# A change to a kernel

A Trainium2 kernel in Tile. Each change is traced through the code before it is run; then its result is given, and at the end why.

## The inputs

From the reference program:

~~~python
D_MODEL = 1024
BATCH = 1
SEQ = 256
DEPTH = 2
DEC_BATCH = 1
DEC_SEQ = 32
PAST_LEN = 512
CHUNK = 64
N_MIXERS = 2
N_A_LAYERS = (DEPTH + 1) // 2
N_B_LAYERS = DEPTH // 2
LRU_WIDTH = D_MODEL
LRU_HEADS = 8
LRU_BLOCK = LRU_WIDTH // LRU_HEADS
LRU_CONV_WIDTH = 4
LRU_C = 8.0
CF_CONV_WIDTH = 31
PEER_HEADS = 8
PEER_NKEYS = 128
PEER_NEXPERTS = PEER_NKEYS * PEER_NKEYS
PEER_DK = 256
PEER_TOPK = 16
PEER_BLOCK = 256
EPS = 1e-6
kernel_name = "hybrid_rglru_conformer_peer_stream"
_first_inputs = setup_inputs
_narrow_inputs = setup_inputs
~~~

The reference program's inputs, by name, type and shape:

~~~text
x_prompt: float32 [1, 256, 1024]
x_sample: float32 [1, 32, 1024]
c_prompt: float32 [1, 1024]
c_sample: float32 [1, 1024]
state_lru_h: float32 [1, 1, 1024]
state_lru_conv: float32 [1, 1, 3, 1024]
state_dwconv: float32 [1, 1, 30, 1024]
ada_w: float32 [2, 1024, 6144]
ada_b: float32 [2, 6144]
norm_mix: float32 [2, 1024]
norm_ffn: float32 [2, 1024]
norm_final: float32 [1024]
lru_w_in: float32 [1, 1024, 2048]
lru_b_in: float32 [1, 2048]
lru_conv_w: float32 [1, 4, 1024]
lru_conv_b: float32 [1, 1024]
lru_gate_a_w: float32 [1, 8, 128, 128]
lru_gate_a_b: float32 [1, 1024]
lru_gate_x_w: float32 [1, 8, 128, 128]
lru_gate_x_b: float32 [1, 1024]
lru_lambda: float32 [1, 1024]
lru_w_out: float32 [1, 1024, 1024]
lru_b_out: float32 [1, 1024]
cf_w_pw1: float32 [1, 1024, 2048]
cf_b_pw1: float32 [1, 2048]
cf_dw_w: float32 [1, 31, 1024]
cf_dw_b: float32 [1, 1024]
cf_ln_g: float32 [1, 1024]
cf_ln_b: float32 [1, 1024]
cf_w_pw2: float32 [1, 1024, 1024]
cf_b_pw2: float32 [1, 1024]
peer_w_q: float32 [2, 1024, 2048]
peer_k1: float32 [2, 128, 128]
peer_k2: float32 [2, 128, 128]
peer_u: float32 [2, 16384, 1024]
peer_v: float32 [2, 16384, 1024]
~~~

## The kernel

This version passes the check below. Parts that the changes do not touch are left out, as marked.

~~~python
import math
from contextlib import ExitStack
import concourse.bass as bass
import concourse.tile as tile
from concourse import mybir
from concourse.masks import make_identity
from concourse._compat import with_exitstack
F32 = mybir.dt.float32
F32R = mybir.dt.float32r
F16 = mybir.dt.float16
BF16 = mybir.dt.bfloat16
I32 = mybir.dt.int32
U32 = mybir.dt.uint32
AF = mybir.ActivationFunctionType
ALU = mybir.AluOpType
AX = mybir.AxisListType
PSUM = bass.MemoryType.PSUM
DRAM = bass.MemoryType.DRAM
P = 128
D = 1024
C = 8
NP = 256
NS = 32
T = NP + NS
NE = 16384
NKEY = 128
HEADS = 8
TOPK = 16
ET = NE // P
EPS = 1e-6
LRU_C = 8.0
CW = 31
NEG = -3.0e38
RUN = [TOPK // (i + 1) for i in range(TOPK)]
OFF = [sum(RUN[:i]) for i in range(TOPK)]
NCAND = sum(RUN)
BIG = ET * NP
@with_exitstack
def trunk_kernel(ctx: ExitStack, tc: tile.TileContext, I: dict, O: list):
    nc = tc.nc
    ctx.enter_context(tc.manual_schedule())
    V, S, G, TE = nc.vector, nc.scalar, nc.gpsimd, nc.tensor
    const = ctx.enter_context(tc.tile_pool(name="const", bufs=1))
    bigp = ctx.enter_context(tc.tile_pool(name="bigp", bufs=1))
    strm = ctx.enter_context(tc.tile_pool(name="strm", bufs=2))
    work = ctx.enter_context(tc.tile_pool(name="work", bufs=2))
    psA = ctx.enter_context(tc.tile_pool(name="psA", bufs=4, space=PSUM))
    psB = ctx.enter_context(tc.tile_pool(name="psB", bufs=4, space=PSUM))
    drp = ctx.enter_context(tc.tile_pool(name="drp", bufs=1, space=DRAM))
    big = bigp.tile([P, BIG], F32, name="big")
    rnd = [bigp.tile([P, C * T], F32R, name=f"rnd{i}") for i in range(2)]
    NSCR = 3840
    scr = bigp.tile([P, NSCR], F32, name="scr")
    xsave = drp.tile([P, C * T], F32, name="xsave")
    hsave = drp.tile([P, D], F32, name="hsave")
    def bview(off, n):
        return big[:, off:off + n]
    def bank(acc=False):
        if acc:
            return psA.tile([P, 512], F32, tag="acc", name="acc")
        return psB.tile([P, 512], F32, tag="b", name="b")
    ident = const.tile([P, P], F32, name="ident")
    make_identity(nc, ident)
    ones = const.tile([P, P], F32, name="ones")
    V.memset(ones, 1.0 / D)
    eps = const.tile([P, 1], F32, name="eps")
    dummy = const.tile([P, 1], F32, name="dummy")
# ... lines 68 to 75 stand in the diff
    dmask = const.tile([P, 32], F32, name="dmask")
    V.tensor_tensor(dmask, ident[:, 0:32], ident[:, 32:64], op=ALU.add)
    V.tensor_tensor(dmask, dmask, ident[:, 64:96], op=ALU.add)
    V.tensor_tensor(dmask, dmask, ident[:, 96:128], op=ALU.add)
    vec_items = []
    vcol = {}
    def vec(name, ap, rows):
        vcol[name] = sum(r for _, _, r in vec_items)
        vec_items.append((name, ap, rows))
    def flat(name):
        ap = I[name]
        return ap.rearrange(" ".join("abcdef"[:len(ap.shape)]) + " -> (" + " ".join("abcdef"[:len(ap.shape)]) + ")")
    def fvec(name, lo=0, n=None, key=None):
        ap = flat(name)
        n = ap.shape[0] if n is None else n
        vec(key or name, ap[lo:lo + n].rearrange("(r p) -> r p", p=P), n // P)
    fvec("c_prompt")
    fvec("c_sample")
    fvec("norm_mix")
    fvec("ada_b")
    for n in ("lru_b_in", "lru_conv_w", "lru_conv_b", "lru_gate_a_b", "lru_gate_x_b", "lru_lambda", "lru_b_out",
              "state_lru_h", "state_lru_conv", "norm_ffn", "norm_final", "cf_b_pw1", "cf_dw_b", "cf_ln_g", "cf_ln_b",
              "cf_b_pw2"):
        fvec(n)
    nrows = sum(r for _, _, r in vec_items)
    nvt = -(-nrows // P)
    vecT = const.tile([P, nvt * P], F32, name="vecT")
    vec_rows = {}
    def load_vec(b, eng):
        rt = vec_rows[b] = scr[:, 2048 + b * P:2048 + (b + 1) * P]
        if nrows < (b + 1) * P:
            V.memset(rt, 0.0)
        r0 = 0
        for name, ap, rows in vec_items:
            lo, hi = max(r0, b * P), min(r0 + rows, (b + 1) * P)
            if lo < hi:
                eng.dma_start(rt[lo - b * P:hi - b * P], ap[lo - r0:hi - r0])
            r0 += rows
    def finish_vec(b):
        pt = bank()
        TE.transpose(pt[:, :P], vec_rows[b], ident)
        V.tensor_copy(vecT[:, b * P:(b + 1) * P], pt[:, :P])
    def vc(name, j=0, n=1):
        return vecT[:, vcol[name] + j:vcol[name] + j + n]
    GRP = ((0, 0, NP), (1, NP, T))
    def v8(off, w=T):
        return bview(off, C * w).rearrange("p (c t) -> p c t", c=C)
    class Item:
        def __init__(self, load, pe, prep=None, split=None, post=None, pre=None, tpe=2.9, use=(0, 0, 0),
                     ring=("raw", 3, 0)):
            self.load, self.pe, self.prep, self.split, self.post, self.pre = load, pe, prep, split, post, pre
            self.tpe, self.use = tpe, use
            self.ring = ring
            self.lead, self.extra = [], []
            self.ahead = 0
# ... lines 131 to 145 left out
    def run_threads(n):
        started = {}
        for th in list(threads):
            if th.group is not None:
# ... lines 150 to 153 left out
            while th.pos < len(th.ops):
# ... lines 155 to 162 left out
                if eng == "Q":
# ... lines 164 to 173 left out
                hop = op[3] if len(op) > 3 else (0 if eng == th.last or th.last is None else 1)
# ... lines 175 to 186 left out
            if th.pos == len(th.ops):
                threads.remove(th)
                if th.group is not None:
# ... lines 190 to 202 left out
    def run_stream():
        N = len(items)
        rings, first = {}, {}
        for k, main in enumerate(items):
# ... lines 207 to 213 left out
        def stage(k, what):
# ... lines 215 to 217 left out
            if what != "pe":
                for e in it.lead:
                    f = getattr(e, what)
                    if f is not None:
# ... lines 222 to 235 left out
            if f is not None:
                f()
            last = "prep" if it.prep is not None else "split" if it.split is not None else "pe"
            if what == last:
                load_next(it.ring)
            for e in it.extra:
                f = getattr(e, what)
                if f is not None:
# ... lines 244 to 281 left out
    def split_w(src, pool_lo=False):
        hi = strm.tile([P, 1024], F32R, tag="hi", name="hi", bufs=3)
        lo = strm.tile([P, 1024], F32R, tag="lo", name="lo", bufs=2)
        S.copy(hi, src)
        (G if pool_lo else V).tensor_tensor(lo, src, hi.bitcast(F32), op=ALU.subtract)
        return hi, lo
    def mm3(ps, w, a, n, start=True, stop=True, chunks_first=False):
        def group(wi, c):
            def f():
                for ai in (0, 1) if wi == 0 else (0,):
                    TE.matmul(ps, w[wi][:, c * P:(c + 1) * P], a[ai][:, c, :n], start=(start and wi == c == ai == 0),
# ... lines 293 to 301 left out
        st = {}
# ... lines 303 to 321 left out
    scT = const.tile([P, C, 32], F32, name="scT")
    V.memset(scT, 0.0)
    adaT = [const.tile([P, 2, 48], F32, name=f"adaT{l}") for l in range(2)]
# ... lines 325 to 327 left out
    def ada_unit(l, u, ring, pre=None, now=False):
        st = {}
        out = []
        for k in range(C):
# ... lines 332 to 335 left out
            def pe(k=k):
                if k == 0:
                    st["ps"] = bank(True)
                for j in range(2):
                    g = k % 2 * 2 + j
                    TE.matmul(st["ps"][32 * g:32 * g + 32, :], scT[:, k, :], st[k][:, j * 512:(j + 1) * 512],
                              start=(k < 2), stop=(k >= C - 2))
            out.append(Item(load, pe, tpe=0.5, ring=(ring[0], len(ring[1]), ring[2]), pre=pre if k == 0 else None))
        def tr(m):
            def f():
                TE.transpose(st["ps"][:, m * P:(m + 1) * P], st["row", m % 2], ident)
            return f
        def cp(m):
            def f():
                row = st["row", m % 2] = work.tile([P, P], F32, tag="vrow", name="arow")
                S.copy(row, st["ps"][:, m * P:(m + 1) * P])
            return f
        def fin():
            src = st["ps"].rearrange("p (m r h w) -> p r h m w", m=4, r=2, h=2)
            b = vc("ada_b", l * 48 + u * 8, 8).rearrange("p (h m) -> p h m", h=2)
            for g in range(2):
                dst = adaT[l][:, g, u * 8:(u + 1) * 8].rearrange("p (h m) -> p h m", h=2)
                V.tensor_tensor(dst, src[:, 0, :, :, g], b, op=ALU.add)
                V.tensor_tensor(dst, src[:, 1, :, :, g], dst, op=ALU.add)
        def post():
            if now:
                row = scr[:, 0:512]
                V.tensor_copy(row, st["ps"])
                for m in range(4):
                    TE.transpose(st["ps"][:, m * P:(m + 1) * P], row[:, m * P:(m + 1) * P], ident)
# ... lines 366 to 376 left out
    def sq_mm(ps, src8, sq8, c):
        S.activation(sq8[:, c, :], src8[:, c, :], AF.Square)
        TE.matmul(ps[:, :T], ones, sq8[:, c, :], start=(c == 0), stop=(c == C - 1))
    def sqrt_ahead():
        S.activation(dummy, eps, AF.Sqrt)
    def rstd_of(ps, between=None):
        r = scr[:, 1536:1536 + T]
        S.activation(r, ps[:, :T], AF.Sqrt, bias=eps)
        if between is not None:
# ... lines 386 to 389 left out
        ps = bank()
# ... lines 391 to 393 left out
    modA = const.tile([P, 2, C], F32, name="modA")
    def mod_scale(l, gname, sc):
        for g, lo, hi in GRP:
            V.scalar_tensor_tensor(modA[:, g], ada8(l, g, sc), 1.0, vc(gname, l * C, C), op0=ALU.add, op1=ALU.mult)
    def sample_mod(l, x8, r, out8, sh, lo=NP):
        bc = [P, C, NS]
        o = out8[:, :, lo:lo + NS]
        G.tensor_tensor(o, x8[:, :, NP:T], r.unsqueeze(1).to_broadcast(bc), op=ALU.mult)
        G.tensor_tensor(o, o, modA[:, 1].unsqueeze(2).to_broadcast(bc), op=ALU.mult)
        G.tensor_tensor(o, o, ada8(l, 1, sh).unsqueeze(2).to_broadcast(bc), op=ALU.add)
    def split_hi(src8, c, lo=0, hi=T):
        S.copy(rnd8[0][:, c, lo:hi], src8[:, c, lo:hi])
    def split_lo(src8, c, lo=0, hi=T):
        V.tensor_tensor(rnd8[1][:, c, lo:hi], src8[:, c, lo:hi], rnd8[0][:, c, lo:hi].bitcast(F32), op=ALU.subtract)
# ... lines 408 to 412 left out
    def shifted(h8, b8, bs):
        hs_ = h8[:, :, NP:T]
        def hi(c):
            S.activation(rnd8[0][:, c, :NP], h8[:, c, :NP], AF.Identity, bias=b8[:, c:c + 1])
        def lo(c):
            V.scalar_tensor_tensor(rnd8[1][:, c, :NP], h8[:, c, :NP], b8[:, c:c + 1],
                                   rnd8[0][:, c, :NP].bitcast(F32), op0=ALU.add, op1=ALU.subtract)
        def sample():
            V.tensor_tensor(hs_, hs_, bs.unsqueeze(2).to_broadcast([P, C, NS]), op=ALU.add)
            S.copy(rnd8[0][:, :, NP:T], hs_)
            V.tensor_tensor(rnd8[1][:, :, NP:T], hs_, rnd8[0][:, :, NP:T].bitcast(F32), op=ALU.subtract)
        return hi, lo, sample
    def to_blocks(fn, dst8, src8, c, lo, hi):
        q, bh = c // 2, c % 2
        for b4 in range(4):
            i0 = slice(32 * b4, 32 * b4 + 32)
            fn(dst8[32 * q:32 * q + 32, 4 * bh + b4, lo:hi], src8[i0, c, lo:hi], b4, i0)
    shp = const.tile([P, 2, C], F32, name="shp")
    def residual(l, x8, tmp8, xm8, ps, c, which, bname, stat):
        for g, lo, hi in GRP:
            V.tensor_scalar(tmp8[:, c, lo:hi], ps[:, lo:hi], vc(bname, c), ada(l, g, which, c),
                            op0=ALU.add, op1=ALU.mult)
        V.tensor_tensor(x8[:, c, :], x8[:, c, :], tmp8[:, c, :], op=ALU.add)
        def mm():
            if c == 0:
                stat["ps"] = bank(True)
            TE.matmul(stat["ps"][:, :T], ones, tmp8[:, c, :], start=(c == 0), stop=(c == C - 1))
        def xm(par):
            def one(dst, src, b4, i0):
                if b4 % 2 != par:
                    return
                q = c // 2
                if c % 2:
                    G.tensor_tensor(xm8[32 * q:32 * q + 32, b4::4, NP:T], x8[i0, c - 1:c + 1, NP:T],
                                    modA[i0, 1, c - 1:c + 1].unsqueeze(2).to_broadcast([32, 2, NS]), op=ALU.mult)
                if par:
                    V.tensor_scalar(dst, src, modA[i0, 0, c:c + 1], None, op0=ALU.mult)
                else:
                    S.activation(dst, src, AF.Copy, scale=modA[i0, 0, c:c + 1])
            return lambda: to_blocks(one, xm8, x8, c, 0, NP)
        threads.append(Thread([("S", 0.35, lambda: S.activation(tmp8[:, c, :], x8[:, c, :], AF.Square), 0),
                               ("P", 0.5, mm)]))
        threads.append(Thread([("S", 0.7, xm(0), 1), ("V", 0.7, xm(1))]))
        if c == C - 2:
            sqrt_ahead()
        if c == C - 2:
            for q in range(4):
                for b4 in range(4):
                    G.tensor_copy(shp[32 * q:32 * q + 32, :, b4::4],
                                  adaT[l][32 * b4:32 * b4 + 32, :, 24 + 2 * q:26 + 2 * q])
    def rows_out(n, *parts):
        ops = []
        for i in range(0, len(parts), 2):
            two = parts[i:i + 2]
            cols = [scr[:, 3400 + k * n:3400 + (k + 1) * n] for k in range(len(two))]
            s = {}
            def fill(two=two, cols=cols):
                for (f, _), c in zip(two, cols):
                    f(c)
            def tr(s=s, cols=cols):
                s["pt"] = bank()
                for k, c in enumerate(cols):
                    TE.transpose(s["pt"][:n, k * P:(k + 1) * P], c, ident)
            def out(i=i, s=s, two=two):
                for k, (_, dst_list) in enumerate(two):
                    ot = scr[:, 640 + (i + k) * P:640 + (i + k + 1) * P]
                    V.tensor_copy(ot[:n], s["pt"][:n, k * P:(k + 1) * P])
                    for r0, r1, dst in dst_list:
# ... lines 481 to 490 stand in the diff
    smx = work.tile([P, 2 * HEADS + 2], F32, name="smx", bufs=1)
    gz = big.rearrange("p (i t) -> p i t", t=NP)
    HK = HEADS * TOPK
# ... lines 494 to 500 stand in the diff
            pt = {}
            def load():
                for i, n in enumerate(("peer_k1", "peer_k2")):
                    nc.sync.dma_start(kr[i], I[n][l])
            def tr():
                pt[0] = bank()
                for i in range(2):
                    TE.transpose(pt[0][:, i * P:(i + 1) * P], kr[i], ident)
            return Thread([("D", 0, load), ("P", 0.2, tr, 4),
                           ("V", 0.3, lambda: V.tensor_copy(kT.rearrange("p n k -> p (n k)"), pt[0][:, :2 * P]))])
        st["keys"] = keys
        def begin():
            r = rstd_of(st["ps"], out[1].split if out[1].late else None)
            hs_ = hp8[:, :, NP:T]
            G.tensor_tensor(hs_, hs_, r[:, NP:T].unsqueeze(1).to_broadcast([P, C, NS]), op=ALU.mult)
            hi, lo, sample = shifted(hp8, shp[:, 0], shp[:, 1])
            staggered((0, lambda b: (G if b in (4, 6) else V).tensor_tensor(hp8[:, b, :NP], hp8[:, b, :NP], r[:, :NP], op=ALU.mult)),
                      (1, hi), (2, lo))
            sample()
            sample_mod(l, x8, r[:, NP:T], hT8, 3)
            nc.sync.dma_start(xsave.rearrange("p (c t) -> p c t", c=C), x8)
            hs = rep8[1]
            def rep():
                V.tensor_copy(rep8[0], hT8[:, :, NP:T].unsqueeze(2).to_broadcast([P, C, 4, NS]))
            def tr(half):
                def f():
                    pt = st["hp", half] = bank()
                    for c in range(4):
                        TE.transpose(pt[:, c * P:(c + 1) * P], rep8[0][:, half * 4 + c].rearrange("p a t -> p (a t)"),
                                     ident)
                return f
            def ev(half):
                def f():
                    S.copy(hs[:, half * 512:(half + 1) * 512], st["hp", half])
                    if half == 1:
                        nc.sync.dma_start(hsave, hs)
                return f
            threads.append(Thread([("V", 1.1, rep), ("P", 0.6, tr(0)), ("S", 0.5, ev(0)), ("P", 0.6, tr(1)),
                                   ("S", 0.5, ev(1))]))
        def hk(o, n, dt=None):
            a = scr[:, o:o + n]
            return (a if dt is None else a.bitcast(dt)).rearrange("p (h k) -> p h k", k=TOPK)
        NH = 2 * HEADS + 2
        NA = NH * TOPK
        vals = [hk(i * NA, NA) for i in range(2)]
        idxs = [hk((2 + i) * NA, NA, U32) for i in range(2)]
        idxf = [hk((2 + i) * NA, NA) for i in range(2)]
        ssc = scr[:, 2240:2752].rearrange("p (i h k) -> p i h k", i=2, h=2)
        def top16(*lst):
            for v_, i_, s_ in lst:
                V.max(v_[:, 0:8], s_)
            for v_, i_, s_ in lst:
                V.max_index(i_[:, 0:8], v_[:, 0:8], s_)
            for v_, i_, s_ in lst:
# ... lines 555 to 559 left out
        def wq_post(h, half):
            def post(ps):
                k = 2 * h + half
                q = scr[:, 1152 + half * T:1152 + (half + 1) * T]
                sc = scr[:, 1728 + half * 256:1728 + half * 256 + 256].rearrange("p (a k) -> p a k", a=2)
                S.copy(q, ps[:, :T])
                def scores():
                    pt = st["sc", k] = bank()
                    for tt in range(2):
                        TE.matmul(pt[:, tt * P:(tt + 1) * P], q[:, tt * P:(tt + 1) * P], kT[:, half],
# ... lines 570 to 573 left out
                    o = (half * 2 + h % 2) * P
                    TE.matmul(st["ss"][32 * j:32 * j + 32, o:o + P], q[:, NP:T], kT[:, half], start=True, stop=True)
                def ev():
                    S.copy(sc.rearrange("p a k -> p (a k)"), st.pop(("sc", k))[:, :2 * P])
                def top():
                    top16(*[(vals[half][:, tt * HEADS + h], idxs[half][:, tt * HEADS + h], sc[:, tt])
                            for tt in range(2)])
                ops = [("P", 0.7, scores), ("S", 0.35, ev), ("V", 1.4, top)]
# ... lines 582 to 590 left out
        def select_ops():
            o = 4 * NA
            cand = scr[:, o:o + NH * NCAND].rearrange("p (h k) -> p h k", h=NH)
# ... lines 594 to 601 left out
            hh = (slice(0, NH // 2), slice(NH // 2, NH))
# ... lines 603 to 606 left out
            for i in range(8):
                add("G", 0.2 + NH * RUN[i] * 0.0024,
                    lambda i=i: G.tensor_tensor(cand[:, :, OFF[i]:OFF[i] + RUN[i]], v2[:, :, :RUN[i]],
                                                v1[:, :, i:i + 1].to_broadcast([P, NH, RUN[i]]), op=ALU.add))
            add("G", 0.55, lambda: G.tensor_tensor(cand[:, :, OFF[8]:], v1[:, :, 8:],
                                                   v2[:, :, 0:1].to_broadcast([P, NH, 8]), op=ALU.add))
            for h in range(0, NH, 2):
                add("V", 1.3, lambda h=h: top16(*[(sv[:, k], ci[:, k], cand[:, k]) for k in (h, h + 1)]))
            def conv():
                for a in hh:
                    V.tensor_copy(pos[:, a], ci[:, a])
                    V.tensor_copy(smx[:, a], sv[:, a, 0])
                for a in hh:
                    V.tensor_tensor(sv[:, a], sv[:, a], smx[:, a].unsqueeze(2).to_broadcast(bc), op=ALU.subtract)
            add("V", 1.1, conv)
            add("S", 0.5, lambda: S.activation(sv, sv, AF.Exp), 1)
            def start1():
                for a in hh:
                    V.tensor_copy(k1[:, a], idxs[0][:, a])
                for a in hh:
                    V.tensor_copy(k2[:, a], idxs[1][:, a])
                for a in hh:
                    V.scalar_tensor_tensor(k1[:, a], k1[:, a], 64.0, offs.unsqueeze(1).to_broadcast(bc),
                                           op0=ALU.mult, op1=ALU.add)
                for a in hh:
                    V.tensor_tensor(dl[:, a, 1:], k1[:, a, 1:], k1[:, a, :15], op=ALU.subtract)
                for a in hh:
                    V.tensor_copy(i1[:, a], k1[:, a, 0:1].to_broadcast(bc))
            def steps(dst, lims):
                def f():
                    for r, lim in lims:
                        for a in hh:
                            V.scalar_tensor_tensor(tmp[:, a], pos[:, a], float(lim),
                                                   dl[:, a, r:r + 1].to_broadcast(bc), op0=ALU.is_ge, op1=ALU.mult)
                        for a in hh:
                            V.tensor_tensor(dst[:, a], dst[:, a], tmp[:, a], op=ALU.add)
                return f
            add("V", 2.1, start1, 0)
            for r in range(1, TOPK, 2):
                add("V", 1.75, steps(i1, [(k, OFF[k]) for k in range(r, min(r + 2, TOPK))]), 0)
            def soft():
                V.tensor_reduce(smx, sv, axis=AX.X, op=ALU.add)
                V.reciprocal(smx, smx)
                for a in hh:
                    V.tensor_tensor(sv[:, a], sv[:, a], smx[:, a].unsqueeze(2).to_broadcast(bc), op=ALU.mult)
            add("V", 1.2, soft, 0)
            def ints():
                for a in hh:
                    V.tensor_copy(ia[:, a], i1[:, a])
                for a in hh:
                    V.tensor_scalar(ib[:, a], ia[:, a], 63, None, op0=ALU.bitwise_and)
                for a in hh:
                    V.tensor_scalar(ia[:, a], ia[:, a], 6, None, op0=ALU.arith_shift_right)
                for a in hh:
                    V.tensor_copy(tmp[:, a], ib[:, a])
            def start2():
                for a in hh:
                    V.tensor_copy(i1[:, a], ia[:, a])
                for a in hh:
                    V.tensor_tensor(pos[:, a], pos[:, a], tmp[:, a], op=ALU.subtract)
                for a in hh:
                    V.tensor_tensor(dl[:, a, 1:], k2[:, a, 1:], k2[:, a, :15], op=ALU.subtract)
                for a in hh:
                    V.tensor_copy(i2[:, a], k2[:, a, 0:1].to_broadcast(bc))
            add("V", 1.7, ints, 0)
# ... lines 672 to 678 stand in the diff
                    for n, a in enumerate((i1, i2, sv)):
                        TE.transpose(pt[:, n * P:(n + 1) * P],
                                     a[:, tt * HEADS:(tt + 1) * HEADS].rearrange("p h k -> p (h k)"), ident)
                return f
            def ev(tt):
                def f():
                    pt = st.pop(("slot", tt))
                    S.copy(sidx[:, :, tt * P:(tt + 1) * P], pt[:, :2 * P].rearrange("p (n t) -> p n t", n=2))
# ... lines 687 to 697 stand in the diff
                f = lambda a: a[:, 2 * HEADS:].rearrange("p h k -> p (h k)")
                V.scalar_tensor_tensor(f(i2), f(i1), float(NKEY), f(i2), op0=ALU.mult, op1=ALU.add)
                V.tensor_copy(gsel, f(sv))
                V.tensor_scalar(eidx, f(i2), float(l * NE), None, op0=ALU.add)
                st["sel"] = True
                start_gates()
            ops += [("P", 0.5, tr(0)), ("P", 0.5, tr(1)), ("S", 0.7, ev(0)), ("S", 0.7, ev(1)), ("V", 2.0, parts),
                    ("V", 0.4, fin, 0)]
            return ops
# ... lines 707 to 735 stand in the diff
                assert st["nt"] == t0
                src = s["ps"].rearrange("p (t i) -> p i t", t=4)
                if nz:
                    V.tensor_tensor(gz[:, :nz, t0:t0 + 4], gz[:, :nz, t0:t0 + 4], src[:, :nz], op=ALU.mult)
                if nz < ET:
                    if ET - nz > 10:
                        last.append(lambda: S.copy(gz[:, nz:, t0:t0 + 4], src[:, nz:]))
                    else:
                        V.tensor_copy(gz[:, nz:, t0:t0 + 4], src[:, nz:])
                st["nt"] = t0 + 4
# ... lines 746 to 753 stand in the diff
        def lo_on_pool(i):
            return st["nt"] < NP or i % 2 == 0
        def z_item(i):
            s = {}
            def load():
                s["raw"] = raw_tile()
                r3 = s["raw"].rearrange("p (e d) -> p e d", e=4)
                rows = U[l, i * P:(i + 1) * P]
                for q in range(4):
                    nc.sync.dma_start(r3[32 * q:32 * q + 32],
                                      rows[:, q * 256:(q + 1) * 256].rearrange("(eb ee) d -> ee eb d", eb=4))
            def prep():
                s["ut"] = strm.tile([P, 1024], F32, tag="ut", name="ut", bufs=2)
                V.transpose(s["ut"].rearrange("p (b e n) -> p e b n", b=8, e=4),
                            s["raw"].rearrange("p (e b n) -> p e b n", e=4, b=8))
            def split():
                pool_lo = lo_on_pool(i)
                it.use = (1.5, 1.3, 2.4) if pool_lo else (2.6, 1.3, 0)
                s["w"] = split_w(s["ut"], pool_lo)
            def joint():
                if i % 2 == 0:
                    st["zb"] = bank()
                return mm3(st["zb"][:, (i % 2) * NP:(i % 2 + 1) * NP], s["w"], rnd8, NP,
                           start=not (i == 1 and out[0].with_next), stop=not (i == 0 and out[0].with_next),
                           chunks_first=i == ET - 1)
            def post():
                ps = st["zb"].rearrange("p (i t) -> p i t", i=2)
                nt = st["nt"]
                dst = gz[:, i - 1:i + 1, :]
                if nt < NP:
                    S.activation(dst[:, :, nt:], ps[:, :, nt:], AF.Gelu_apprx_tanh)
                if nt:
                    S.activation(ps[:, :, :nt], ps[:, :, :nt], AF.Gelu_apprx_tanh)
                    V.tensor_tensor(dst[:, :, :nt], ps[:, :, :nt], dst[:, :, :nt], op=ALU.mult)
                st["nz"] = i + 1
            it = Item(load, lambda: [f() for f in joint()], prep=prep, split=split, post=post if i % 2 else None, tpe=2.9)
            it.joint = joint
            return it
        hs_v = scr[:, 2 * D:3 * D]
        lz = scr[:, 2 * D:3 * D].rearrange("p (s t) -> p s t", s=NS)
        fin = {}
        def s_up(s):
            gt = scr[:, (s % 2) * D:(s % 2 + 1) * D]
            def ga():
                if s == 0:
                    nc.sync.dma_start(hs_v, hsave)
                G.indirect_dma_start(out=gt, out_offset=None, in_=Uf,
                                     in_offset=bass.IndirectOffsetOnAxis(ap=eidx[:, s:s + 1], axis=0))
            def dot():
                V.scalar_tensor_tensor(gt, gt, 1.0, hs_v, op0=ALU.mult, op1=ALU.mult, accum_out=zs[:, s:s + 1])
            ops = [("R", 1.6, None), ("G", 0.1, ga), ("V", 1.3, dot, 2)]
            if s == NS - 1:
                def act():
                    S.activation(zs, zs, AF.Gelu_apprx_tanh)
                def mid():
                    V.tensor_tensor(zs, zs, gsel, op=ALU.mult)
                    V.tensor_tensor(lz, dmask.unsqueeze(1).to_broadcast([P, NS, NS]),
                                    zs.unsqueeze(2).to_broadcast([P, NS, NS]), op=ALU.mult)
# ... lines 812 to 815 left out
        def s_down(s):
# ... lines 817 to 824 left out
            def mm():
                if s == 0:
                    st["sps"] = bank()
                for j in range(2):
                    for half in range(2):
                        g = 2 * j + half
                        TE.matmul(st["sps"][32 * g:32 * g + 32, :], lz[:, s + j], gt[j][:, half * 512:(half + 1) * 512],
                                  start=(s == 0), stop=(s == NS - 2))
            ops = [("C", 0, lambda: st.get("nv", 0) > 4 * D // NP), ("R", 1.6, None), ("G", 0.1, ga(0)),
                   ("R", 1.6, None), ("G", 0.1, ga(1)), ("P", 1.0, mm, 3)]
# ... lines 835 to 839 left out
        def v_item(i):
# ... lines 841 to 844 left out
            def split():
                if i == 0:
                    assert st["nt"] == NP
# ... lines 848 to 856 left out
            def pe():
                if i == 0:
                    for tt in range(2):
                        for half in range(2):
                            acc[tt][half] = bank(True)
# ... lines 862 to 868 left out
                if i == ET - 1:
                    for half in range(2):
                        for f in late:
                            f(1, (half,))
            def mms(tt, halves):
                w = wsp[i // 2]
                c0 = (i % 2) * NP + tt * P
                for b, aa in ((0, (0, 1)), (1, (0,))):
                    for a in aa:
                        for half in halves:
                            TE.matmul(acc[tt][half], w[a][:, c0:c0 + P], s["w"][b][:, half * 512:(half + 1) * 512],
# ... lines 880 to 885 left out
        for i in range(ET):
            z = z_item(i)
            if i == 0:
                z.pre, z.pre_first, z.with_next = begin, True, True
                nl, z.ahead = ((7, 4), (8, 2))[l]
                z.lead = ada_list[:nl]
                del ada_list[:nl]
# ... lines 893 to 895 left out
            if 1 <= i <= HEADS:
                for half in range(2):
                    out.append(dense_item(I["peer_w_q"][l], 2 * i - 2 + half, wq_post(i - 1, half), perm=True,
# ... lines 899 to 909 left out
    def sample_out(l, st, x8, tm, done):
        s = {}
        sq, r = scr[:, 0:C * NS].rearrange("p (c t) -> p c t", c=C), scr[:, C * NS:(C + 1) * NS]
        def ev():
            S.copy(tm, st["sps"])
        def tr():
            s["pt"] = bank()
            for c in range(4):
                TE.transpose(s["pt"][:, c * P:(c + 1) * P], tm[:, c * P:(c + 1) * P], ident)
        def up():
            red = scr[:, 3328:3328 + 256].rearrange("p (c h t) -> p c h t", c=4, h=2)
# ... lines 921 to 926 left out
        def mm():
            s["ps"] = bank()
            for c in range(C):
                TE.matmul(s["ps"][:, :NS], ones, sq[:, c, :], start=(c == 0), stop=(c == C - 1))
        return [("S", 0.5, ev), ("P", 0.6, tr), ("V", 1.5, up),
                ("S", 0.4, lambda: S.activation(sq, x8[:, :, NP:T], AF.Square)), ("P", 0.6, mm),
                ("S", 0.3, lambda: S.activation(r, s["ps"][:, :NS], AF.Sqrt, bias=eps)),
                ("V", 0.3, lambda: V.reciprocal(r, r)), ("X", 0, lambda: done(r), 0)]
    tst = const.tile([P, 8], F32, name="tst")
    def rows_of(col8, dst, o=512):
        s = {}
        def diag(h):
            def f():
                s["d"] = scr[:, o:o + 512]
# ... lines 941 to 944 left out
        def mm(h):
            def f():
                s["ps"] = bank()
                TE.matmul(s["ps"], ones, s["d"], start=True, stop=True)
            return f
        def ev(h):
            return lambda: S.activation(dst[:, h * 512:(h + 1) * 512], s["ps"], AF.Copy, scale=float(D))
        return [op for h in range(2) for op in (("V", 0.9, diag(h)), ("P", 0.9, mm(h)), ("S", 0.5, ev(h)))]
    def token_rows(x8, xt):
        s = {}
        def tr(tt, h):
            def f():
                s["ps"] = bank()
                for c in range(4):
                    TE.transpose(s["ps"][:, c * P:(c + 1) * P], x8[:, 4 * h + c, tt * P:(tt + 1) * P], ident)
            return f
        def ev(tt, h):
            return lambda: S.copy(xt[:, tt, h * 512:(h + 1) * 512], s["ps"])
        return [op for tt in range(2) for h in range(2) for op in (("P", 0.5, tr(tt, h)), ("S", 0.5, ev(tt, h)))]
    HALF = [slice(h * 512, (h + 1) * 512) for h in range(2)]
# ... lines 965 to 973 left out
    def inv_rms(t0, t1):
        rs = tst[:, 4 + t0:4 + t1]
        def first():
            V.tensor_tensor(rs, tst[:, t0:t1], tst[:, 2 + t0:2 + t1], op=ALU.add)
            S.activation(rs, rs, AF.Sqrt, bias=eps, scale=1.0 / D)
        return first, lambda: V.reciprocal(rs, rs), rs
    def with_ada(its, units, ride, lead):
        for k, it in enumerate(its):
# ... lines 982 to 990 left out
    def chain(f, g):
        def h():
            if f is not None:
# ... lines 994 to 1018 left out
    sp = const.tile([P, 6, C], F32, name="sp")
# ... lines 1020 to 1027 left out
    def x_T():
        rest_of_vectors()
        for c in range(C):
            pt = bank()
            for tt in range(2):
                TE.transpose(pt[:, tt * P:(tt + 1) * P], xin[:, tt * D + c * P:tt * D + (c + 1) * P], ident)
            TE.transpose(pt[:, NP:T], xin[:NS, 2 * D + c * P:2 * D + (c + 1) * P], ident[:NS, :NS])
# ... lines 1035 to 1039 left out
    def x_scaled():
# ... lines 1041 to 1046 left out
        G.tensor_tensor(hs_, x8[:, :, NP:T], r[:, NP:T].unsqueeze(1).to_broadcast(bc), op=ALU.mult)
        G.tensor_tensor(hs_, hs_, modA[:, 1].unsqueeze(2).to_broadcast(bc), op=ALU.mult)
    def x_shifted():
        hi, lo, sample = shifted(hT8, ada8(0, 0, 0), ada8(0, 1, 0))
        sample()
        staggered((0, hi), (1, lo))
# ... lines 1053 to 1062 left out
    def softplus():
        lam = vc("lru_lambda", 0, C)
        S.activation(sp[:, 0], lam, AF.Abs)
        S.activation(sp[:, 0], sp[:, 0], AF.Exp, scale=-1.0)
# ... lines 1067 to 1080 left out
    def rec_post(c):
        def post(ps):
            S.activation(XP[:, c, PO:PO + NP], ps[:, :NP], AF.Identity, bias=vc("lru_b_in", C + c))
            S.activation(XP[:, c, SO:SO + NS], ps[:, NP:T], AF.Identity, bias=vc("lru_b_in", C + c))
            def conv():
                for lo, hi, o0 in ((0, NP, PO), (NP, T, SO)):
                    n = hi - lo
                    V.tensor_scalar(XC[:, c, lo:hi], XP[:, c, o0 - 3:o0 - 3 + n], vc("lru_conv_w", c),
                                    vc("lru_conv_b", c), op0=ALU.mult, op1=ALU.add)
                    for k in range(1, 4):
                        V.scalar_tensor_tensor(XC[:, c, lo:hi], XP[:, c, o0 - 3 + k:o0 - 3 + k + n],
                                               vc("lru_conv_w", k * C + c), XC[:, c, lo:hi], op0=ALU.mult, op1=ALU.add)
            s = {}
            def gates():
                for n in range(2):
                    s[n] = bank()
                    TE.matmul(s[n][:, :T], GW[:, n, c], XC[:, c, :], start=True, stop=True)
            def sig():
                for n, dst, b in ((0, RA, "lru_gate_a_b"), (1, IB, "lru_gate_x_b")):
                    S.activation(dst[:, c, :], s[n][:, :T], AF.Sigmoid, bias=vc(b, c))
                S.activation(ML[:, c, :], RA[:, c, :], AF.Tanh, scale=sp[:, 4, c:c + 1])
# ... lines 1102 to 1107 left out
    def lru_tail():
        n = {"g": 0, "v1": 0, "sq": 0, "v2": 0, "gelu": 0}
        def ex(c):
            S.activation(RA[:, c, :], RA[:, c, :], AF.Exp, scale=sp[:, 5, c:c + 1])
# ... lines 1112 to 1207 left out
    GLU = v8(o, SW); o += C * SW
# ... lines 1209 to 1221 left out
    OW = SW - 30
    wv = scr[:, 3072:3072 + 2 * P].rearrange("p (b r) -> p b r", b=2)
    TAPS = scr[:, 3584:3584 + 4 * CW]
    CA = [scr[:, 640 + i * 320:640 + i * 320 + OW] for i in range(2)]
    CG, CT = scr[:, 3072:3072 + OW], [bview(XTO + i * 320, OW) for i in range(9)]
    CM, CD, CV = (scr[:, 1536 + (i + 1) * T:1536 + (i + 2) * T] for i in range(3))
# ... lines 1228 to 1243 left out
    def conv_consts():
        ops = []
        s = {}
        def tr():
            s["pt"], s["pu"] = bank(), bank()
            for b in range(2):
                TE.transpose(s["pt"][:, b * P:(b + 1) * P], RTS[:, b * P:(b + 1) * P], ident)
                TE.transpose(s["pu"][:, b * 120:(b + 1) * 120], RTS[:120, (3 + b) * P:(4 + b) * P], ident[:120, :120])
            TE.transpose(s["pt"][:, 2 * P:2 * P + 4 * CW], RTS[:4 * CW, 2 * P:3 * P], ident[:4 * CW, :4 * CW])
        def ev():
# ... lines 1254 to 1259 left out
        ops = [("P", 0.8, tr), ("V", 1.2, ev)]
        for c in BY_SHIFT:
            def ex(c=c):
                src = wv[:, c // 4].rearrange("p (j c q) -> p c q j", j=8, c=4)[:, c % 4]
                G.tensor_tensor(DWW[:, c - BY_SHIFT[0]], src.unsqueeze(3).to_broadcast([P, 4, 8, 32]),
                                dmask.unsqueeze(1).unsqueeze(1).to_broadcast([P, 4, 8, 32]), op=ALU.mult)
# ... lines 1266 to 1283 left out
    def pre_pw1():
# ... lines 1285 to 1296 left out
        for h in range(2):
            S.activation(TMB[:, 0, HALF[h]], XTB[:, 0, HALF[h]], AF.Copy, scale=rs[:, 0:1])
# ... lines 1299 to 1301 left out
        def tr(c):
            pt[c] = bank()
            for tt in range(2):
                TE.transpose(pt[c][:, tt * P:(tt + 1) * P], TMB[:, tt, c * P:(c + 1) * P], ident)
        def ev(c):
# ... lines 1307 to 1309 left out
            else:
                S.activation(hT8[:, c, :NP], pt[c][:, :NP], AF.Identity, bias=b, scale=a)
        staggered((0, tr), (1, ev), (2, lambda c: split_hi(hT8, c, 0, NP)), (3, lambda c: split_lo(hT8, c, 0, NP)))
# ... lines 1313 to 1315 left out
        for c in range(0, C, 2):
            def back(c=c):
                s["ps"] = bank()
                for k in range(2):
                    for tt in range(2):
                        TE.transpose(s["ps"][:, (2 * k + tt) * P:(2 * k + tt + 1) * P],
# ... lines 1322 to 1326 left out
    def gt_post(c):
        def post(ps):
            S.activation(scr[:, (c % 2) * T:(c % 2 + 1) * T], ps[:, :T], AF.Sigmoid, bias=vc("cf_b_pw1", C + c))
        return post
    def val_post(c):
        def post(ps):
            sg = scr[:, (c % 2) * T:(c % 2 + 1) * T]
# ... lines 1334 to 1342 left out
    def conv_vector(c):
        last = c == C - 1
        own = 21 if last else CW
        def some(k0, k1):
            def f():
                for k in range(k0, k1):
                    dst, src = CA[k % 2], GLU[:, c, k:k + OW]
                    if k == 0:
                        V.tensor_scalar(dst, src, tap(c, k), vc("cf_dw_b", c), op0=ALU.mult, op1=ALU.add)
                    elif k == 1:
                        V.tensor_scalar(dst, src, tap(c, k), None, op0=ALU.mult)
                    else:
                        V.scalar_tensor_tensor(dst, src, tap(c, k), dst, op0=ALU.mult, op1=ALU.add)
                if k1 == own:
# ... lines 1357 to 1359 left out
                    for lo, hi, o0 in ((0, NP, 0), (NP, T, DSO - 30)):
                        V.tensor_tensor(D8[:, c, lo:hi], CA[0][:, o0:o0 + hi - lo], CA[1][:, o0:o0 + hi - lo],
                                        op=ALU.add)
            return f
        def other(k):
            def f():
                dst = CG if k == own else CT[k - own - 1]
                S.activation(dst, GLU[:, c, k:k + OW], AF.Copy, scale=tap(c, k))
                if k > own:
                    G.tensor_tensor(CG, CG, dst, op=ALU.add)
# ... lines 1370 to 1375 left out
        ops.append(("X", 0, lambda: centred(c), 0))
# ... lines 1377 to 1380 left out
    def conv_shift(c0):
# ... lines 1382 to 1389 left out
        def conv(i):
            def f():
                s["ps"] = bank()
                for j in range(8):
                    for q in range(4):
                        TE.matmul(s["ps"][32 * q:32 * q + 32, :OW], DWW[:, i0 + i, q, j],
# ... lines 1396 to 1403 left out
    def centred(c):
# ... lines 1405 to 1408 left out
        def mean():
            st1["m1"] = bank(True)
            TE.matmul(st1["m1"][:, :T], ones, D8[:, c, :], start=True, stop=True)
        threads.append(Thread([("P", 0.3, mean),
                               ("S", 0.4, lambda: S.activation(CM, st1["m1"][:, :T], AF.Copy, scale=float(C))),
                               ("X", 0, lambda: moments(c), 0)]))
    def moments(c):
# ... lines 1416 to 1419 left out
        def mm():
# ... lines 1421 to 1423 left out
            TE.matmul(st1["s1"][:, :T], ones, D8[:, c, :], start=(n == 1), stop=(n == C))
            TE.matmul(st1["s2"][:, :T], ones, sq8[:, c, :], start=(n == 1), stop=(n == C))
        threads.append(Thread([("V", 0.4, sub), ("S", 0.4, sq), ("P", 0.5, mm)]))
    def pre_pw2():
# ... lines 1428 to 1432 left out
        r = scr[:, 1536:1536 + T]
# ... lines 1434 to 1436 left out
        S.activation(r, CV, AF.Sqrt, bias=eps)
# ... lines 1438 to 1444 left out
        def hi(c):
# ... lines 1446 to 1449 left out
        staggered((0, lambda c: V.tensor_tensor(D8[:, c, :], D8[:, c, :], r, op=ALU.mult)),
                  (1, lambda c: S.activation(hT8[:, c, :], D8[:, c, :], AF.Silu, bias=vc("cf_ln_b", c),
                                             scale=vc("cf_ln_g", c))),
                  (2, hi), (3, lambda c: split_lo(hT8, c)))
    a2 = [it for u in (4, 2, 3) for it in ada_unit(1, u, rd)]
    d = []
    for n, c in enumerate((0, 1, 3, 4, 2, 5, 6, 7)):
# ... lines 1457 to 1465 left out
    def state1():
        def part(o, dst):
            return (lambda so: V.tensor_copy(so.rearrange("p (k c) -> p c k", c=C), GLU[:, :, o:o + 15]),
                    [(0, 120, dst.rearrange("k (c p) -> (k c) p", p=P))])
        return rows_out(120, *[part(o0 + 15 * b, dst[0, 0, 15 * b:15 * b + 15]) for b in range(2)
                               for o0, dst in ((DPO + NP - 30, dw_p), (DSO + NS - 30, dw_s))])
# ... lines 1472 to 1487 left out
    def side1(r):
        def norm():
            bc = [P, C, NS]
            V.tensor_tensor(ys8, x8c[:, :, NP:T], r.unsqueeze(1).to_broadcast(bc), op=ALU.mult)
            V.tensor_tensor(ys8, ys8, vc("norm_final", 0, C).unsqueeze(2).to_broadcast(bc), op=ALU.mult)
        s = {}
        ops = [("V", 0.9, norm)]
        for h in range(2):
            def tr(h=h):
                s["ps"] = bank()
                for c in range(4):
                    TE.transpose(s["ps"][:NS, c * P:(c + 1) * P], ys8[:, 4 * h + c, :], ident)
            def ev(h=h):
# ... lines 1501 to 1503 left out
            ops += [("P", 0.5, tr), ("S", 0.5, ev)]
# ... lines 1505 to 1515 left out
    def y_out(tt, h, rs):
# ... lines 1517 to 1519 left out
        else:
            S.activation(z, z, AF.Copy, scale=rs)
# ... lines 1522 to 1556 left out
def kernel(**inputs):
# ... lines 1558 to 1568 left out
    for i, (shape, dtype) in enumerate(_OUTS):
# ... lines 1570 to 1575 left out
~~~

## The check

Each version is built for the chip and then run in the instruction-level simulator with its race detector on. The run must end, and the outputs must be finite and agree with the reference within bounds. A version can fail by a data race, a semaphore race, a deadlock, NaN or inf, wrong values, a read of memory that it has not written, or a refusal by the build. The simulator fills memory that was never written with NaN and refuses most reads of bytes that still belong to an earlier tile. Tile gives a tile its slot at its first write; tiles of one tag take their slots in the order in which the code first writes them, while other ready work may be reordered; a deadlock over slots is found when the kernel is built.

## Change 1, to the kernel above

~~~diff
--- before.py
+++ after.py
@@ -68,8 +68,12 @@
     V.memset(eps, EPS)
     one1 = const.tile([P, 1], F32, name="one1")
     V.memset(one1, 1.0)
-    iota = const.tile([P, P], F32, name="iota")
-    G.iota(iota, [[1, P]], base=0, channel_multiplier=0, allow_small_or_imprecise_dtypes=True)
+    ONE, PITCH, IR = 130, 132, 5
+    iota = const.tile([P, ONE], F32, name="iota")
+    iota_h = const.tile([P, IR, ONE // IR + 2], F16, name="iota_h")
+    iota5 = iota_h[:, :, 0:ONE // IR]
+    G.iota(iota, [[1, ONE]], base=0, channel_multiplier=0, allow_small_or_imprecise_dtypes=True)
+    V.tensor_copy(iota5, iota.rearrange("p (a b) -> p a b", a=IR))
     offs = const.tile([P, TOPK], F32, name="offs")
     for i in range(TOPK):
         G.memset(offs[:, i:i + 1], float(OFF[i]))
@@ -481,10 +485,9 @@
                         nc.sync.dma_start(dst, ot[r0:r1])
             ops += [("V", 0.4, fill), ("P", 0.2, tr), ("V", 0.4, out)]
         return ops
-    sidx = scr[:, 0:NP].bitcast(F16).rearrange("p (n t) -> p n t", n=2)
-    smant = scr[:, NP:2 * NP].bitcast(F16).rearrange("p (n t) -> p n t", n=2)
-    iota4 = scr[:, 3 * NP:4 * NP].bitcast(F16).rearrange("p (i t) -> p i t", t=4)
-    sexp = scr[:, 2 * NP:3 * NP]
+    sidx = scr[:, 0:2 * NP].rearrange("p (n t) -> p n t", n=2)
+    smant = scr[:, 2 * NP:4 * NP].rearrange("p (n t) -> p n t", n=2)
+    sexp = scr[:, 4 * NP:5 * NP]
     eidx = work.tile([P, NS], U32, name="eidx", bufs=1)
     gsel = work.tile([P, NS], F32, name="gsel", bufs=1)
     zs = work.tile([P, NS], F32, name="zs", bufs=1)
@@ -494,7 +497,7 @@
     def peer_items(l, st, x8, sq8, hT8, hp8, rep8, ada_list):
         U, VV = I["peer_u"], I["peer_v"]
         Uf, Vf = U.rearrange("l e d -> (l e) d"), VV.rearrange("l e d -> (l e) d")
-        st.update({"nz": 0, "nt": 0, "nm": 0, "nl": 0})
+        st.update({"nz": 0, "nt": 0, "nm": 0})
         kT = scr[:, 2752:2752 + 2 * P].rearrange("p (n k) -> p n k", n=2)
         def keys():
             kr = [scr[:, 3072 + i * P:3072 + (i + 1) * P] for i in range(2)]
@@ -672,7 +675,8 @@
             add("V", 1.7, start2, 0)
             for r in range(1, TOPK, 2):
                 add("V", 1.75, steps(i2, [(k, k) for k in range(r, min(r + 2, TOPK))]), 0)
-            gate, man = scr[:, 4 * NP:5 * NP], scr[:, 5 * NP:6 * NP]
+            gate, man = scr[:, 5 * NP:6 * NP], scr[:, 6 * NP:7 * NP]
+            half = scr[:, 7 * NP:7 * NP + NP // 2].bitcast(F16)
             def tr(tt):
                 def f():
                     pt = st["slot", tt] = bank()
@@ -687,11 +691,11 @@
                     S.copy(gate[:, tt * P:(tt + 1) * P], pt[:, 2 * P:3 * P])
                 return f
             def parts():
-                V.tensor_copy(iota4, iota.unsqueeze(2).to_broadcast([P, P, 4]))
                 V.tensor_scalar(man.bitcast(I32), gate.bitcast(I32), 0x007FFFFF, 0x44800000,
                                 op0=ALU.bitwise_and, op1=ALU.bitwise_or)
                 V.tensor_scalar(gate.bitcast(I32), gate.bitcast(I32), 0x7F800000, None, op0=ALU.bitwise_and)
-                V.tensor_copy(smant[:, 0], man)
+                V.tensor_copy(half, man)
+                V.tensor_copy(smant[:, 0], half)
                 V.tensor_scalar(sexp, gate, 1.0 / 1024, None, op0=ALU.mult)
                 V.tensor_tensor(smant[:, 1], man, smant[:, 0], op=ALU.subtract)
             def fin():
@@ -707,29 +711,24 @@
         def start_select():
             threads.append(Thread(select_ops()))
         def four(i, dt):
-            return scr[:, i * NP:(i + 1) * NP].bitcast(dt).rearrange("p (i t) -> p i t", t=4)
+            o = 5 * NP + i * 2 * PITCH
+            return scr[:, o:o + 2 * PITCH].bitcast(dt).rearrange("p (t i) -> p t i", t=4)
         def gate_ops(g):
             t0 = 4 * g
-            hi, lo, b4 = [four(4 + 3 * (g % 3) + i, dt) for i, dt in enumerate((F16, F16, BF16))]
-            one = four(13 + g % 2, F16)
-            tok = slice(t0, t0 + 4)
+            hi, lo, b4 = [four(3 * (g % 3) + i, dt) for i, dt in enumerate((F16, F16, BF16))]
             s = {}
-            row = lambda a: a.unsqueeze(1).to_broadcast([P, P, 4])
             def eq():
-                V.tensor_tensor(b4, iota4, row(sidx[:, 1, tok]), op=ALU.is_equal)
-                V.tensor_tensor(one, iota4, row(sidx[:, 0, tok]), op=ALU.is_equal)
-                V.tensor_tensor(hi, one, row(smant[:, 0, tok]), op=ALU.mult)
-            def exps():
                 for j in range(4):
-                    S.activation(b4[:, :, j], b4[:, :, j], AF.Copy, scale=sexp[:, t0 + j:t0 + j + 1])
-            def low():
-                (V if g % 2 else G).tensor_tensor(lo, one, row(smant[:, 1, tok]), op=ALU.mult)
-                st["nl"] += 1
+                    for dst, idx, by in ((b4, sidx[:, 1], sexp), (hi, sidx[:, 0], smant[:, 0]),
+                                         (lo, sidx[:, 0], smant[:, 1])):
+                        t = t0 + j
+                        V.tensor_scalar(dst[:, j, 0:ONE], iota5, idx[:, t:t + 1], by[:, t:t + 1],
+                                        op0=ALU.is_equal, op1=ALU.mult)
             def mm():
                 s["ps"] = bank(True)
                 for j in range(4):
                     for a in (hi, lo):
-                        TE.matmul(s["ps"][:, j * P:(j + 1) * P], b4[:, :, j], a[:, :, j], start=a is hi, stop=a is lo)
+                        TE.matmul(s["ps"][:, j * P:(j + 1) * P], b4[:, j, 0:P], a[:, j, 0:P], start=a is hi, stop=a is lo)
                 st["nm"] += 1
             def ev():
                 nz = st["nz"]
@@ -746,8 +745,8 @@
                 if t0 == NP - 4:
                     for j in range(NS):
                         threads.append(Thread(s_up(j), group=("up%d" % l, 2)))
-            return [("C", 0, lambda: st["nm"] >= g - 2 and st["nl"] >= g - 1), ("Q", 0, None), ("X", 0, eq, 0),
-                    ("X", 0, low, 0 if g % 2 else 1), ("X", 0, exps, g % 2), ("X", 0, mm, 1), ("X", 0, ev, 2)]
+            return [("C", 0, lambda: st["nm"] >= g - 2), ("Q", 0, None), ("X", 0, eq, 0), ("X", 0, mm, 1),
+                    ("X", 0, ev, 1)]
         def start_gates():
             for g in range(NP // 4):
                 threads.append(Thread(gate_ops(g), group=("gate%d" % l, 5)))
~~~

### Trace

1. The diff, hunk by hunk.
- Const: `iota` grows from [P,128] to [P,130] F32. A new `iota_h` [P,5,28] F16 has the view `iota5` [P,5,26], filled by a VectorE copy.
- `scr` map: `sidx` 0..512, `smant` 512..1024 and `sexp` 1024..1280, all F32 now. `iota4` is gone.
- `st`: the counter "nl" goes.
- Selection tail: `gate` 1280..1536, `man` 1536..1792, `half` 1792..1920 as F16.
- `parts`: the mantissa is rounded through `half`.
- Gates: `four` has a new base and pitch; one loop of `tensor_scalar` replaces `eq`, `exps` and `low`. `mm` reads `[:, j, 0:P]`. The condition and hops change.

2. Are the iota bytes written before use? `G.iota(iota, [[1, ONE]]...)` writes all 130 columns. The copy reads `iota.rearrange("p (a b) -> p a b", a=IR)`, which is 5 x 26 = 130, and writes `iota5`. Row a starts at element 28a, so value 26a+b sits at 28a+b. Columns 26 and 27 of each row are never written, and `iota5` stops at 26, so no read meets them. Values 0..129 are exact in F16.

3. Is the new `tensor_scalar` legal? The output `dst[:, j, 0:ONE]` is [P,130], the input [P,5,26]: equal element counts, different shapes. Streaming order gives output column n the value n. The input row pitch is 56 bytes and each run has 26 elements; the output starts on 4-byte boundaries, since 264 bytes separate tokens. Both scalars, `idx[:, t:t+1]` and `by[:, t:t+1]`, are [P,1] F32, and the Trainium skill's VectorE page requires two pointer scalars to share a dtype, which they do. Everything is in SBUF. The Trainium skill does not say whether equal shapes are demanded, only that the engine handles streams of elements; this stays a small open risk of refusal.

4. Do the gate buffers fit in `scr`? `four(i)` starts at 1280 + 264i with i = 3*(g%3)+0..2.
- g=0: i=0,1,2, covering 1280..2072.
- g=1: 2072..2864.
- g=2: 2864..3656.
- g=3 returns to 1280. g=63 has 63%3=0, again 1280.
The top, 3656, is under NSCR=3840. Each block holds 528 two-byte elements, 4 x 132. Columns 130 and 131 stay unwritten, but `mm` reads only 0:128.

5. Can a gate overwrite operands still to be read? `st["nm"] >= g - 2` at g=3 needs nm >= 1, so the matmuls of group 0 stand before the writes of group 3 in program order, and dependency tracking then orders the write after the read. At g=63 it needs 61, so group 60 has been issued. `low` no longer runs on GpSimd as a separate op, so the dropped `nl` test guarded only work that is gone. The printed gate code no longer names "nl"; the other `nl` is a local of the ada list.

6. Live scalars against buffers: `sidx`, `smant` and `sexp` end at 1280, exactly where `four(0)` begins. `gate`, `man` and `half` do overlap `four`, but their last read is in `parts`, and `start_gates()` is called from `fin`, afterwards. The end of the gates starts `s_up`, which writes 0..2048, after the last gate's reads have been issued.

7. Does the wider tail clobber the selection's own arrays? `fin` still reads the last 32 columns of `i1`, `i2` and `sv` after `ev` and `parts` have written 0..1920; formerly the reach was 0..1536. The transposes `tr(0)`, `tr(1)` precede `ev(0)`, so only `fin` matters. `cand` spans 1152 to 1152+18*50 = 2052. `sv` is written while `cand` is read, so it cannot lie in 1152..2052. The offsets of `i1` and `i2` are in left-out lines, so this cannot be closed from the print.

8. Are the values unchanged? `man` lies in [1024, 2048); `half` rounds it to F16 and `smant[:, 0]` takes that back as F32, so `hi` is exact in F16. `man - smant[:, 0]` is at most 0.5 and is rounded to F16 at the write of `lo`, as the old F16 store did. `sexp` is a power of two, exact in BF16. The one-hot times scalar equals the old product. Indices 0..127 never match columns 128 and 129. Output rows still come from `b4` and columns from `hi` and `lo`; `src` still reads "(t i)".

9. PSUM and order: each token opens with `start=a is hi` on its own 128 columns and closes with `lo` before the next token starts, so a cleared bank costs no unfinished sum. The acc bank is now released one hop after `mm` instead of two, so fewer of the four are open at once. `assert st["nt"] == t0` relies on group order, which shorter equal hops do not disturb.

10. Space per partition, in bytes. `big` 131072, `rnd` 18432, `scr` 15360, sum 164864. `strm`: hi 12288, lo 8192, ut 8192, and raw 12288 if `raw_tile` uses three buffers of that pool, sum 40960. That makes 205824. Const as printed before: 5420. Work: vrow 1024, smx 72, three tiles of 128, sum 1480. Before: 212724. The change adds 8 + 280 = 288, giving 213012, against 224 - 16 KiB = 212992. With 32-byte padding the figures are 212832 and 213152. The excess is tiny and hinges on `raw_tile`, whose body is left out, and on a limit that the Trainium skill gives only as about 208 KiB. So a refusal over space is a real possibility, not a proven one.

11. Weighing. No race, stale read or wrong value follows from the printed lines. The open risks are the space sum of step 10 first, then the unequal shapes of step 3, and last the hidden offsets of step 7. The riskiest new access is the rewrite of the gate buffers every third group, closed by `("C", 0, lambda: st["nm"] >= g - 2)`. The forecast is a pass by a narrow margin, with a build refusal as the main alternative.

Verdict before the run: it passes the check (chance of passing: 56 in 100).

### Result

The version was refused by the build.

~~~text
ValueError: Not enough space for pool "work" with 1.46875 kb per partition, max_allocated=0 in MemoryType.SB. There was 1.15625 kb per partition left
  Pool allocated at kernel.py:46
  line 1572, in kernel: trunk_kernel(tc, args, outs)
~~~

## Trying a fix

Step 10 found this fault: `work` needs 1.46875 kb, or 1504 bytes, and 1.15625 kb, or 1184, were left. The missing 320 bytes are what the change adds with padding: 32 for `iota` at 130 columns and 288 for `iota_h`. A repair must return all 320; `scr` above 3656 is free of the new gate buffers.

~~~diff
--- before.py
+++ after.py
@@ -70,9 +70,8 @@
     V.memset(one1, 1.0)
     ONE, PITCH, IR = 130, 132, 5
-    iota = const.tile([P, ONE], F32, name="iota")
-    iota_h = const.tile([P, IR, ONE // IR + 2], F16, name="iota_h")
+    iota = const.tile([P, P], F32, name="iota")
+    iota_h = scr[:, 3656:3726].bitcast(F16).rearrange("p (a b) -> p a b", a=IR)
     iota5 = iota_h[:, :, 0:ONE // IR]
-    G.iota(iota, [[1, ONE]], base=0, channel_multiplier=0, allow_small_or_imprecise_dtypes=True)
-    V.tensor_copy(iota5, iota.rearrange("p (a b) -> p a b", a=IR))
+    G.iota(iota, [[1, P]], base=0, channel_multiplier=0, allow_small_or_imprecise_dtypes=True)
     offs = const.tile([P, TOPK], F32, name="offs")
     for i in range(TOPK):
@@ -749,4 +748,7 @@
                     ("X", 0, ev, 1)]
         def start_gates():
+            V.tensor_copy(iota5[:, 0:4], iota[:, 0:104].rearrange("p (a b) -> p a b", a=4))
+            V.tensor_copy(iota5[:, 4, 0:24], iota[:, 104:P])
+            V.memset(iota5[:, 4, 24:26], -1.0)
             for g in range(NP // 4):
                 threads.append(Thread(gate_ops(g), group=("gate%d" % l, 5)))
~~~

`iota` is back at 512 bytes and `iota_h` costs nothing, so exactly 1504 bytes remain for `work`. The table takes 3656..3726, above the last gate buffer and inside the 3840 that the old gates used. It is filled after the last reads in `fin`, for each layer, and all 130 values are written. What remains is a hidden user of that tail during the gates, the unequal shapes, and the hidden offsets of `i1`, `i2` and `sv`. Chance of passing: 77 in 100.

The patched version passed the check.

The run confirms that returning the 320 bytes lets every pool fit, and that the table at 3656 to 3726 of `scr` passes; it was not run on a chip. This cures the fault. It gives up the separate const tile of `iota_h` and the single fill at setup: each layer now refills the table with two copies and a memset. That left-out lines leave the tail alone during the gates is supported by this run only.

## Why change 1 failed

The rule that decides the case comes from the message: all SBUF pools that are open at the same time must fit in one partition's space together, and "work" is refused when what is left is smaller than its padded slots. Before the change there was no slack: the other SBUF pools left 1504 bytes and "work" took all of them, so any further const tile would have been refused.

On a chip. The build refuses this version, so no program exists and nothing reaches a chip.

The trace in hindsight. Step 10 found the right place, and the final weighing named it the first open risk yet forecast a pass. Step 10 wrote "The excess is tiny" and "a real possibility, not a proven one". Yet both of its totals for the changed kernel, 213012 and 213152, were above its own limit of 212992, while both totals for the passing kernel, 212724 and 212832, were below it. A tiny excess refuses as surely as a large one.

The step gave the growth as 288 bytes; its second pair of totals already implied the padded figure, 320. By that pair the changed kernel is 160 bytes over 212992, half of the real shortfall. So either the usable space was smaller than the rounded limit or the left-out lines hold a tile that the sum missed.

The printed `ring=("raw", 3, 0)` supported the three raw slots that the sum assumed.

Step 6 gave the writes of `s_up` as 0..2048. That covers only `gt`: at `s == 0` the DMA into `hs_v` also writes 2048..3072, over gate buffers, and `mid` later writes `lz` there. It has no part in the refusal.

The shape doubt of step 3 and the offsets of step 7 stand in lines that the patched version keeps, and that version passed the check.

To carry over. When a change adds or widens SBUF tiles or adds slots in a kernel that nearly fills a partition, add up every slot of the pools that are open at the same time, padded to 32 bytes. If the total exceeds the limit by any amount, forecast a refusal. If it lies just below, the fit is proven only when the limit is exact and every tile is printed.
